# A change to a kernel

A Trainium2 kernel in raw Bass. Each change is traced through the code before it is run; then its result is given, and at the end why.

## The inputs

From the reference program:

~~~python
D_MODEL = 1024
BATCH = 1
SEQ = 256
DEPTH = 1
EPS = 1e-6
GDN_HEADS = 4
GDN_DK = 128
GDN_DV = 128
CONV_K = 4
CHUNK = 64
SWA_HEADS = 8
SWA_DH = 64
DILATED_BRANCHES = ((128, 1), (512, 4), (2048, 16))
SWA_BLOCK = 128
REL_BUCKETS = 32
REL_MAX_DIST = 2048
N_EXPERTS = 32
TOP_K = 4
D_FF = D_MODEL
SWIGLU_LIMIT = 7.0
SWIGLU_ALPHA = 1.702
MOE_BLOCK = 256
IN_WIDTHS = (GDN_HEADS * GDN_DK, GDN_HEADS * GDN_DK, GDN_HEADS * GDN_DV, GDN_HEADS * GDN_DV,
             GDN_HEADS, GDN_HEADS, SWA_HEADS * SWA_DH, SWA_HEADS * SWA_DH, SWA_HEADS * SWA_DH)
IN_DIM = sum(IN_WIDTHS)
CONV_DIM = 2 * GDN_HEADS * GDN_DK + GDN_HEADS * GDN_DV
MIX_WIDTH = GDN_HEADS * GDN_DV + SWA_HEADS * SWA_DH
kernel_name = 'hymba_gdn_dilated_swa_moe'
_drawn_inputs = setup_inputs
def setup_inputs(seed: int = 0) -> dict:
    key = jax.random.key(seed)
    ks = jax.random.split(key, 18)
    f32 = jnp.float32
    L = DEPTH
    nrm = jax.random.normal
    dt = jnp.exp(jax.random.uniform(ks[5], (L, GDN_HEADS), f32, math.log(1e-3), math.log(1e-1)))
    return {
        'x': nrm(ks[0], (BATCH, SEQ, D_MODEL), f32),
        'norm1_w': 1.0 + 0.05 * nrm(ks[1], (L, D_MODEL), f32),
        'w_in': nrm(ks[2], (L, D_MODEL, IN_DIM), f32) * D_MODEL ** -0.5,
        'conv_w': nrm(ks[3], (L, CONV_K, CONV_DIM), f32) * CONV_K ** -0.5,
        'a_log': jnp.log(jax.random.uniform(ks[4], (L, GDN_HEADS), f32, 1.0, 16.0)),
        'dt_bias': dt + jnp.log(-jnp.expm1(-dt)),
        'gdn_norm_w': 1.0 + 0.05 * nrm(ks[6], (L, GDN_DV), f32),
        'q_norm_w': 1.0 + 0.05 * nrm(ks[7], (L, SWA_DH), f32),
        'k_norm_w': 1.0 + 0.05 * nrm(ks[8], (L, SWA_DH), f32),
        'rel_bias': 0.5 * nrm(ks[9], (REL_BUCKETS, SWA_HEADS), f32),
        'w_out': nrm(ks[10], (L, MIX_WIDTH, D_MODEL), f32) * MIX_WIDTH ** -0.5,
        'norm2_w': 1.0 + 0.05 * nrm(ks[11], (L, D_MODEL), f32),
        'w_router': nrm(ks[12], (L, D_MODEL, N_EXPERTS), f32) * D_MODEL ** -0.5,
        'b_router': 0.01 * nrm(ks[13], (L, N_EXPERTS), f32),
        'w_gate_up': nrm(ks[14], (L, N_EXPERTS, D_MODEL, 2 * D_FF), f32) * D_MODEL ** -0.5,
        'b_gate_up': 0.01 * nrm(ks[15], (L, N_EXPERTS, 2 * D_FF), f32),
        'w_down': nrm(ks[16], (L, N_EXPERTS, D_FF, D_MODEL), f32) * D_FF ** -0.5,
        'b_down': 0.01 * nrm(ks[17], (L, N_EXPERTS, D_MODEL), f32),
    }
def setup_inputs(seed=0):
    import zlib
    import numpy as np
    out = dict(_drawn_inputs(seed))
    spreads = {}
    factors = {'k_norm_w': 4.171, 'b_gate_up': 8.0, 'b_down': 8.0}
    for name, (base, spread) in spreads.items():
        noise = np.random.default_rng([zlib.crc32(name.encode()), seed]).standard_normal(out[name].shape)
        drawn = base * np.exp(spread * noise) if base else spread * noise
        out[name] = __import__('jax').numpy.asarray(drawn.astype(out[name].dtype))
    for name, factor in factors.items():
        out[name] = (out[name] * factor).astype(out[name].dtype)
    return out
~~~

## The kernel

This version passes the check below. Parts that the changes do not touch are left out, as marked.

~~~python
import math
from contextlib import ExitStack
import concourse.bass as bass
import numpy as np
from concourse import mybir
ALU = mybir.AluOpType
ACT = mybir.ActivationFunctionType
AX_X = mybir.AxisListType.X
F32 = mybir.dt.float32
I32 = mybir.dt.int32
U32 = mybir.dt.uint32
P = 128
EPS = 1e-6
HG, DK = 4, 128
HS, DH = 8, 64
# ... lines 16 to 18 left out
N_EXP, TOP_K = 32, 4
# ... lines 20 to 41 left out
    table[bucket, np.arange(seq + P)] = 1.0
    table[REL_BUCKETS] = np.where(held > 0, np.log(np.maximum(held, 1)), MASKED)
    return table
# ... lines 45 to 53 stand in the diff
ORDER = attention_order()
PE_STAGES = {1, 2, 7, "K", 8, 9, 10, 11, "Q", 12, 13}
DVE_STAGES = PE_STAGES | {"E", "M", "N"}
ACT_STAGES = {7, "M", "N"}
# ... lines 58 to 64 left out
    for kind, t, s in ORDER:
# ... lines 66 to 75 left out
class Tally:
    def __init__(self, eng, sem):
        self.eng, self.sem, self.n = eng, sem, 0
    def mark(self, ins):
        ins.then_inc(self.sem, 1)
        self.n += 1
    def step(self, ins):
        self.mark(ins)
        self.eng.wait_ge(self.sem, self.n)
def hybrid_layer(nc, x, norm1_w, w_in, conv_w, a_log, dt_bias, gdn_norm_w, q_norm_w, k_norm_w,
                 rel_bias, w_out, norm2_w, w_router, b_router, w_gate_up, b_gate_up, w_down,
                 b_down, dist_table, out):
    S, D = x.shape[1], x.shape[2]
    T = S // P
    KT = D // P
# ... lines 91 to 93 left out
    MAXB = N_EXP + (S * TOP_K - N_EXP) // SLOTS + 1
# ... lines 95 to 97 left out
    with ExitStack() as ctx:
        def sb(name, shape, dt=F32):
            return ctx.enter_context(nc.sbuf_tensor(name, shape, dt))
        def sem(name):
            return ctx.enter_context(nc.semaphore(name))
        SLOT = 2048
        ZPAD, ZSWA, MATS = 12 * (S + 4), 3 * T * 512, 6 * 512
        store = sb("store", [P, 4 * SLOT + ZPAD + ZSWA + MATS + 12 * SLOT])
        REST = 4 * SLOT + ZPAD + ZSWA + MATS
        END = REST + 8 * SLOT
        SIDE = END + 2 * SLOT
        assert ZPAD + ZSWA + MATS >= 4 * SLOT + 1024
        flow = sb("flow", [P, T * D + 2 * SLOT + T * D + 12 * S])
        hx = flow[:, 0:T * D].rearrange("p (t d) -> p t d", t=T)
# ... lines 112 to 119 left out
        bias = store[:, SIDE:SIDE + SLOT].rearrange("p (h s) -> p h s", h=HS)
# ... lines 121 to 124 left out
        ident = sb("ident", [P, P])
        ones = sb("ones", [P, P])
        ucum = sb("ucum", [P, P])
        ustr = sb("ustr", [P, P])
# ... lines 129 to 132 left out
        col = sb("col", [P, 64])
# ... lines 134 to 136 left out
        oh4 = sb("oh4", [P, MAXB])
# ... lines 138 to 142 left out
        nrm = sb("nrm", [P, 8, 32])
# ... lines 144 to 147 left out
        hn = arena1
        xT = arena2
        hnT = conv[:, 0:HG].rearrange("p c s -> p (c s)").rearrange("p (k n) -> p k n", n=P)
# ... lines 151 to 155 left out
        mix_gdn, mix_swa = conv[:, HG:2 * HG], conv[:, 2 * HG:3 * HG]
# ... lines 157 to 159 left out
        MAT = [dict(N=mats[:, 3 * t + 0], L=mats[:, 3 * t + 1], A=mats[:, 3 * t + 2],
                    D=zpm[:, 3 * t + 0], E=zpm[:, 3 * t + 1], F=zpm[:, 3 * t + 2],
# ... lines 162 to 164 left out
        n_cols = MAT[0]["E"][:, 0:P].rearrange("p (g j) -> p g j", j=FINE)
        n_sq, t_sq = (MAT[0]["F"][0:BLOCKS, FINE * FINE * i:FINE * FINE * (i + 1)] for i in range(2))
        t_new = MAT[1]["E"][0:BLOCKS, 0:FINE * FINE]
        t_cols = MAT[1]["F"][:, 0:P].rearrange("p (g i) -> p g i", i=FINE)
# ... lines 169 to 171 left out
        wout = store[:, REST + 4 * SLOT:REST + 8 * SLOT].rearrange("p (k n) -> p k n", n=D)
        bgu = store[:, REST - 512:REST]
        cv = flow[:, 2 * T * D + 2 * SLOT:].rearrange("p (m n) -> p m n", n=512)
        pad, xgT, gt, up, sg, actT = (cv[:, m] for m in range(6))
        xgT_second = pad
        qk = qkT[:].rearrange("p a b s -> p (a b s)").rearrange("p (m n) -> p m n", n=512)
        actT_last, SGT_last, yb_last = pad, xgT[:, 0:S], sg
        yb = qk[:, 0]
# ... lines 180 to 185 stand in the diff
        SG = qk[:, 2, 0:T * 2 * SLOTS].rearrange("p (t s) -> p t s", t=T)
        RM = qk[:, 2, 256:256 + T * MAXB].rearrange("p (t b) -> p t b", t=T)
        GB = qk[:, 2, 256 + T * MAXB:256 + 2 * T * MAXB].rearrange("p (t b) -> p t b", t=T)
        r3 = qk[:, 3]
# ... lines 190 to 195 left out
        mask = [r3[:, 384 + 32 * t:416 + 32 * t] for t in range(T)]
# ... lines 197 to 209 left out
        bank = [ctx.enter_context(nc.psum_tensor(f"bank{i}", [P, 512], F32)) for i in range(8)]
# ... lines 211 to 230 left out
        w12_psum, w12_ready, wr_ready = sem("w12_psum"), sem("w12_ready"), sem("wr_ready")
# ... lines 232 to 245 left out
        n_ready, st_n, ld_n, t_ready, st_t, ld_t = (
            sem(n) for n in ("n_ready", "st_n", "ld_n", "t_ready", "st_t", "ld_t"))
        s_psum, s_max, p_exp, p_ready, pt_psum, pt_ready, o_psum, o_ready = (
# ... lines 249 to 254 stand in the diff
            sem(n) for n in ("cnt_psum", "nb_ready", "end_psum", "rank_psum", "rt_psum", "rt_ready", "tab_psum",
                             "tab_ready"))
        w_used = sem("w_used")
# ... lines 258 to 261 left out
        S_ready, SG_ready, oh_ready, SGT_psum, SGT_ready = (
            sem(n) for n in ("S_ready", "SG_ready", "oh_ready", "SGT_psum", "SGT_ready"))
# ... lines 264 to 270 left out
        seeded, cnt_read = sem("seeded"), sem("cnt_read")
        block = ctx.enter_context(nc.Block())
        win = w_in[0].rearrange("(k p) n -> p k n", p=P)
# ... lines 274 to 279 stand in the diff
        def slot_at(slot, odd=0):
            if slot < 4:
                return slot * SLOT + odd * 4 * SLOT
# ... lines 283 to 288 left out
        def heads(ap, h=HG):
            return ap.rearrange("p (h n) -> p h n", h=h)
        def wide(cols, n):
            return cols.unsqueeze(2).to_broadcast([cols.shape[0], cols.shape[1], n])
        def each_head(mask):
            return mask.unsqueeze(1).to_broadcast([P, HG, P])
        def h_rows(t, k):
            return hn[:, t, k * P:(k + 1) * P]
        def expert_tile(e_ap, tile):
            if tile < 4:
                half, m = divmod(tile, 2)
                src = w_gate_up[0][e_ap, half * 4 * P:(half + 1) * 4 * P, :]
                return src.rearrange("a (p m i) n -> p m (a i n)", p=P, m=2)[:, m]
            half = tile - 4
            src = w_down[0][e_ap, half * 4 * P:(half + 1) * 4 * P, :]
# ... lines 304 to 306 left out
        def expert_half(e_ap, half):
            src = w_gate_up[0][e_ap, half * 4 * P:(half + 1) * 4 * P, :]
# ... lines 309 to 313 left out
        def _(sp):
            sp.dma_start(hx[:, 0, :], x[0, 0:P, :]).then_inc(ld_x[0], 16)
            sp.dma_start(hx[:, 1, :], x[0, P:2 * P, :]).then_inc(ld_x[1], 16)
# ... lines 317 to 321 left out
            sp.dma_start(wba[:, :, 0:2 * HG], win[:, :, C_BA:C_BA + 2 * HG]).then_inc(ld_ba, 16)
# ... lines 323 to 352 left out
            sp.dma_start(wout, w_out[0].rearrange("(k p) n -> p k n", p=P)).then_inc(ld_wout, 16)
            for i in (3, 0, 1, 2):
                sp.wait_ge(z_psum, 2 * (3 if i == 3 else 4 + i) + 3)
                sp.dma_start(tile_dst(i), expert_tile(slice(0, 1), i)).then_inc(ld_tile[i], 16)
            sp.wait_ge(ld_tile[2], 16)
            sp.dma_start(tile_dst(2, 1), expert_tile(slice(1, 2), 2)).then_inc(ld_tile[2], 16)
            sp.dma_start(extra[:, D:], expert_tile(slice(1, 2), 4)[:, D:]).then_inc(ld_extra, 16)
            sp.wait_ge(s_psum, 6)
            sp.dma_start(wr, w_router[0].rearrange("(k p) e -> p k e", p=P)).then_inc(ld_wr, 16)
# ... lines 362 to 364 left out
            sp.dma_start(side[:, 0:SLOT], expert_tile(slice(1, 2), 3)[:, 0:SLOT]).then_inc(ld_side, 16)
            sp.wait_ge(o_psum, 6)
            sp.wait_ge(gdn_dve, DVE_DONE[1, 12])
            sp.dma_start(tile_dst(1, 1), expert_tile(slice(1, 2), 1)).then_inc(ld_tile[1], 16)
# ... lines 369 to 371 left out
            for c in range(2):
                rows = slice(2 * N_EXP + N_EXP * c, 3 * N_EXP + N_EXP * c)
                sp.dma_start(bdn[rows, :], b_down[0][:, c * 512:(c + 1) * 512]).then_inc(ld_moe, 16)
            sp.wait_ge(pt_psum, 6)
            sp.wait_ge(gdn_dve, DVE_DONE[1, "N"])
            sp.dma_start(side[:, SLOT:], expert_tile(slice(1, 2), 3)[:, SLOT:]).then_inc(ld_tile[3], 16)
            sp.wait_ge(gdn_psum, PE_DONE[1, 13])
            sp.dma_start(tile_dst(0, 1), expert_tile(slice(1, 2), 0)).then_inc(ld_tile[0], 16)
# ... lines 380 to 386 stand in the diff
            def load_down(m, e, off):
                for hf in range(2):
                    sp.wait_ge(wdn_used, 2 * m + (2 * off + hf - 1))
                    sp.dma_start(tile_dst(4 + hf), expert_tile(bass.ds(e, 1), 4 + hf)).then_inc(ld_tile[4 + hf], 16)
            def load_rows(m):
                for i in range(4):
                    sp.wait_ge(wgu_used, 4 * m + i - 3)
                    sp.wait_ge(ld_tile[i], 16 * m + 16)
                    sp.dma_start(tile_dst(i, (m + 1) % 2), expert_tile(slice(m + 1, m + 2), i)).then_inc(ld_tile[i], 16)
            def load_early():
                load_rows(1)
                sp.wait_ge(wdn_used, 1)
                sp.dma_start(tile_dst(4), expert_tile(slice(2, 3), 4)).then_inc(ld_tile[4], 16)
                sp.wait_ge(wdn_used, 2)
                sp.dma_start(tile_dst(5), expert_tile(slice(1, 2), 5)).then_inc(ld_tile[5], 16)
                load_rows(2)
                sp.wait_ge(wdn_used, 3)
                sp.dma_start(extra[:], expert_tile(slice(2, 3), 5)).then_inc(ld_extra, 16)
                sp.wait_ge(wdn_used, 4)
                sp.dma_start(tile_dst(5), expert_tile(slice(3, 4), 5)).then_inc(ld_tile[5], 16)
                load_rows(3)
                sp.wait_ge(wdn_used, 5)
                sp.dma_start(tile_dst(4), expert_tile(slice(3, 4), 4)).then_inc(ld_tile[4], 16)
# ... lines 410 to 448 left out
            dst, src = [tile_dst(i, odd) for i in range(2)], [expert_tile(bass.ds(e_last, 1), 4 + i) for i in range(2)]
            sp.wait_ge(wgu_used, 4 * three_less + 6)
            for i, f in enumerate(END_PIECES):
                half, last = f // 4, (END_PIECES + (KT,))[i + 1] - f
                c = slice(f % 4 * D, (f % 4 + last) * D)
                sp.dma_start(dst[half][:, c], src[half][:, c]).then_inc(ld_end[i], 16)
            for t in range(T):
                sp.wait_ge(out_left, t + 1)
                sp.dma_start(out[0, t * P:(t + 1) * P, 0:512], hx[:, t, 0:512]).then_inc(st_out, 16)
# ... lines 458 to 521 left out
        def _(act):
# ... lines 523 to 530 left out
            for t in range(T):
                act.wait_ge(ld_x[t], 16)
                st.step(act.activation(junk[:, t, :], hx[:, t, :], ACT.Square, accum_out=nrm[:, 0, t:t + 1]))
                xs.mark(act.activation(nrm[:, 1, t:t + 1], nrm[:, 0, t:t + 1], ACT.Sqrt, bias=col[:, 0:1],
                                       scale=1.0 / D))
# ... lines 536 to 544 left out
            for dst, src in small:
                act.dma_start(dst, src).then_inc(ld_small, 16)
            z = Tally(act, z_evac)
            def evac(u):
                act.wait_ge(z_psum, {1: 1, 0: 2}.get(u, u + 1))
                src = bank[z_bank(u)]
# ... lines 551 to 560 left out
            def flip(u):
# ... lines 562 to 564 left out
                z.mark(act.activation(qkT[:, a, :, t * P:(t + 1) * P],
                                      heads(bank[z_bank(f"f{u}")][:]), ACT.Copy,
                                      scale=col[:, 17 + a:18 + a]))
# ... lines 568 to 573 left out
            def square(u):
                act.wait_ge(silu_ready, si.n)
                v = conv[:, CONV_AT[u]:CONV_AT[u] + 2, :].rearrange("p c s -> p (c s)")
                l2q.mark(act.activation(L2_SQ[u - 1], v, ACT.Square))
# ... lines 578 to 599 left out
            Tally(act, k_logs).mark(act.activation(gd[:, 3], gd[:, 3], ACT.Ln, bias=col[:, 0:1]))
            silu(3)
            square(3)
            evac(4)
            act.wait_ge(k_folded, 2)
            da.mark(act.activation(gd[:, 2], gd[:, 4], ACT.Exp, scale=-1.0))
# ... lines 606 to 612 left out
            square(4)
            evac(5)
            evac(6)
            silu(5)
# ... lines 617 to 640 stand in the diff
                                        hx[:, t, :].rearrange("q (h p i) -> q h i p", h=2, i=4), ACT.Copy,
                                        scale=nrm[:, 1, 2 + t:3 + t]))
            def exps(t):
                act.wait_ge(lg_max, t + 1)
                le.mark(act.activation(ex[t], lg[t][:, 0:N_EXP], ACT.Exp, bias=nrm[:, 7, t:t + 1]))
            def fetch_table(func):
                st.step(act.activation(nrm[:, 0, 8:9], col[:, 2:3], func))
            for kind, a, s in ORDER:
# ... lines 649 to 653 left out
                elif kind == "n":
                    act.wait_ge(swa_ss, 4)
                    Tally(act, swa_root).mark(act.activation(nrm[:, 3], nrm[:, 2], ACT.Sqrt,
                                                                 bias=col[:, 0:1], scale=1.0 / DH))
                elif kind == "f":
                    flip(a)
                elif kind == "gdn":
# ... lines 661 to 664 left out
                    elif s == "N":
                        act.wait_ge(gdn_dve, DVE_DONE[a, "M"])
                        gdn.mark(act.activation(nrm[:, 6, 4 * a:4 * a + 4], nrm[:, 5, 4 * a:4 * a + 4],
                                                ACT.Sqrt, scale=1.0 / DK))
                    elif s in ACT_STAGES:
                        X, Y = stage_banks(a, s)
                        act.wait_ge(gdn_psum, PE_DONE[a, s])
                        gdn.mark(act.copy(m["N"], X[:]))
                elif kind == "S":
# ... lines 674 to 676 left out
                    for h in range(n):
                        w = 512 // n
                        pe_.mark(act.activation(sc[:, g % 2, h * w:(h + 1) * w], sc[:, g % 2, h * w:(h + 1) * w],
                                                ACT.Exp, bias=nrm[:, 4, 8 * (g % 2) + h:8 * (g % 2) + h + 1],
                                                accum_out=nrm[:, 4, 16 + 8 * (g % 2) + h:17 + 8 * (g % 2) + h]))
                elif kind == "T":
                    act.wait_ge(pt_psum, a + 1)
                    if a >= 2:
                        act.wait_ge(o_psum, a - 1)
                    pr.mark(act.copy(pt[:, a % 2], bank[7][:]))
# ... lines 687 to 692 stand in the diff
            h_sums(1)
            h_normed(1)
            exps(1)
# ... lines 696 to 702 stand in the diff
                act.activation(sg, gt, ACT.Sigmoid, scale=ALPHA).then_inc(sig_ready, 1)
            def evacuate(b):
                act.wait_ge(SGT_psum, b + 1)
                act.copy(SGT, bank[7][:, 0:S]).then_inc(SGT_ready, 1)
            def window(b):
                at8 = act.value_load(win_at[0:1, bass.ds(b, 1)], min_val=0, max_val=KT * S * TOP_K)
                act.wait_ge(wgu_used, 4 * b)
                act.copy(xgT.rearrange("p (i h s) -> p i h s", i=4, h=2),
                         flow[:, bass.ds(at8, KT * SLOTS)].rearrange("p (s h i) -> p i h s", h=2, i=4)
                         ).then_inc(xgT_ready, 1)
            def output(b, src, dst=yb):
                act.wait_ge(wdn_used, 2 * b + 2)
                act.copy(dst, src[:]).then_inc(y_ready, 1)
# ... lines 716 to 755 left out
            act.copy(SGT_last, bank[6][:, 0:S]).then_inc(SGT_ready, 1)
            output(two_less, bank[7])
            output(two_less + 1, bank[5], yb_last)
            for t in range(T):
                act.wait_ge(acc_done, 2 * t + 2)
                act.copy(hx[:, t, 512:D], bank[H_BANK[2 * t + 1]][:]).then_inc(out_right, 1)
                act.wait_ge(out_right, t + 1)
                act.dma_start(out[0, t * P:(t + 1) * P, 512:D], hx[:, t, 512:D]).then_inc(st_right, 16)
        @block.vector
        def _(dve):
# ... lines 766 to 813 left out
            def picked_sums(first, dst):
                dve.wait_ge(l2_psum, first + 2)
                src = bank[L2_BANK[first]][:, P * first:P * first + S].rearrange("p (n i) -> p n i", i=N_EXP)
# ... lines 817 to 864 left out
            for t in range(T):
                dve.wait_ge(gcrow_psum, t + 1)
                for h in range(HG):
                    c, row = slice(h * P, (h + 1) * P), bank[t][:, h * P:(h + 1) * P]
                    dve.scalar_tensor_tensor(out=MAT[t]["N"][:, c], in0=row, scalar=gd[:, 11, t, h:h + 1],
# ... lines 870 to 872 left out
                    last = dve.scalar_tensor_tensor(out=MAT[t]["A"][:, c], in0=row, scalar=gd[:, 5, t, h:h + 1],
# ... lines 874 to 879 left out
            st.step(dve.tensor_scalar(gd[:, 9], gd[:, 9], EPS, EPS * DK * DK, ALU.add, ALU.mult))
            dve.wait_ge(dec_act, 6)
            gdn, ss, sn = Tally(dve, gdn_dve), Tally(dve, swa_ss), Tally(dve, swa_normed)
# ... lines 883 to 900 stand in the diff
                st.step(dve.max(top[t], lg[t][:, 0:N_EXP]))
                st.step(dve.memset(top[t][:, TOP_K:8], -LOWEST))
                st.step(dve.match_replace(left[t], top[t], lg[t], LOWEST))
                mr.mark(dve.tensor_scalar(mask[t], left[t][:, 0:N_EXP], 1e38, None, ALU.is_gt))
                st.mark(dve.tensor_scalar(gone[t], left[t][:, 0:N_EXP], 1e38, -ABSENT, ALU.is_gt, ALU.mult))
                lm.step(dve.tensor_scalar(nrm[:, 7, t:t + 1], top[t][:, 0:1], -1.0, None, ALU.mult))
            def place(t):
                dve.wait_ge(rank_psum, t + 1)
                st.step(dve.scalar_tensor_tensor(out=rm[t], in0=bank[5][:, 32 * t:32 * t + N_EXP], scalar=ABSENT,
                                                 in1=gone[t], op0=ALU.add, op1=ALU.add))
# ... lines 911 to 913 left out
            def shares(t):
                dve.wait_ge(lg_exp, t + 1)
                st.step(dve.tensor_tensor(share[t], ex[t], mask[t], ALU.mult))
                st.step(dve.reduce_sum(nrm[:, 7, 2 + t:3 + t], share[t], AX_X))
                st.step(dve.reciprocal(nrm[:, 7, 4 + t:5 + t], nrm[:, 7, 2 + t:3 + t]))
# ... lines 919 to 936 left out
            for kind, a, s in ORDER:
                if kind == "z":
                    if 8 <= a <= 10:
                        u = a - 8
                        dve.wait_ge(swa_sq, u + 1)
                        ss.mark(dve.reduce_sum(nrm[:, 2, 8 * u:8 * u + 8], heads(sc[:, u % 2], HS), AX_X))
                    continue
                if kind == "n":
                    dve.wait_ge(swa_sq, 4)
                    ss.mark(dve.reduce_sum(nrm[:, 2, 24:32], heads(sc[:, 1], HS), AX_X))
                    dve.wait_ge(swa_root, 1)
                    st.step(dve.reciprocal(nrm[:, 3], nrm[:, 3]))
                    for u in range(2 * T):
# ... lines 950 to 966 stand in the diff
                    Tally(dve, wr_ready).mark(dve.tensor_tensor(wr, wr, wide(w12[:, KT:2 * KT], N_EXP), ALU.mult))
                    continue
                if kind == "G":
# ... lines 970 to 973 left out
                    continue
                if kind == "M":
                    place(a)
                    continue
                if kind == "gdn":
# ... lines 979 to 987 left out
                        gdn.mark(dve.tensor_tensor(m["A"], Y[:], m["A"], ALU.mult))
# ... lines 989 to 1002 left out
                        gdn.mark(dve.tensor_copy(m["D"], Y[:]))
                    elif s == "K":
                        st.step(dve.tensor_tensor(heads(m["I"]), heads(Y[:]), wide(gd[:, 10, t], P), ALU.mult))
                        gdn.mark(dve.tensor_tensor(m["H"], m["H"], m["I"], ALU.subtract))
                    elif s == 8:
                        st.step(dve.tensor_copy(m["F"], Y[:]))
# ... lines 1009 to 1013 left out
                            st.mark(dve.tensor_tensor(heads(m["I"]), heads(Y[:]), wide(gd[:, 8, t], P), ALU.mult))
                        gdn.mark(dve.tensor_tensor(m["E"], X[:], m["V"], ALU.add))
                    elif s == 11:
                        gdn.mark(dve.tensor_tensor(m["E"], Y[:], m["V"], ALU.add))
# ... lines 1018 to 1021 left out
                            st.step(dve.tensor_copy(m["F"], Y[:]))
                            gdn.mark(dve.tensor_copy(m["D"], X[:]))
                        else:
                            st.step(dve.tensor_tensor(heads(m["F"]), heads(Y[:]), wide(gd[:, 7, t], P), ALU.mult))
                            gdn.mark(dve.tensor_tensor(m["D"], X[:], m["F"], ALU.add))
                    elif s == "M":
                        dve.wait_ge(gdn_act, ACT_DONE[t, "M"])
# ... lines 1029 to 1031 left out
                    elif s == "N":
                        dve.wait_ge(gdn_act, ACT_DONE[t, "N"])
                        dve.wait_ge(gsilu, 1)
                        st.step(dve.reciprocal(nrm[:, 6, 4 * t:4 * t + 4], nrm[:, 6, 4 * t:4 * t + 4]))
                        st.step(dve.tensor_tensor(heads(m["D"]), heads(m["D"]), wide(nrm[:, 6, 4 * t:4 * t + 4], P),
                                                  ALU.mult))
                        gdn.mark(dve.tensor_tensor(m["D"], m["D"], gate[:, t], ALU.mult))
# ... lines 1039 to 1044 left out
                if kind == "S":
# ... lines 1046 to 1049 left out
                    for r in range(2):
# ... lines 1051 to 1053 left out
                        else:
                            o_ = heads(sc[:, g % 2], 4)[:, r:4:2, :]
                            i_ = swa_s[r][:, 0:S].rearrange("p (h j) -> p h j", h=2)
                            b_ = bias[:, 4 * g + r:4 * g + 4:2, P:2 * P]
                        st.step(dve.tensor_tensor(o_, i_, b_, ALU.add))
                    c0 = 8 * (g % 2)
                    st.step(dve.reduce_max(nrm[:, 4, c0:c0 + n], heads(sc[:, g % 2], n), AX_X))
                    sm.mark(dve.tensor_scalar(nrm[:, 4, c0:c0 + n], nrm[:, 4, c0:c0 + n], -1.0, None, ALU.mult))
                elif kind == "P":
# ... lines 1063 to 1065 left out
                    st.step(dve.reciprocal(nrm[:, 4, c0:c0 + n], nrm[:, 4, c0:c0 + n]))
                    v = heads(sc[:, g % 2], n)
                    pr.mark(dve.tensor_tensor(v, v, wide(nrm[:, 4, c0:c0 + n], 512 // n), ALU.mult))
                else:
                    dve.wait_ge(o_psum, g + 1)
                    if g >= 2:
                        orr.mark(dve.tensor_copy(mix_swa[:, g - 2, P:2 * P], bank[7][:, 0:P]))
                    else:
                        orr.mark(dve.tensor_copy(mix_swa[:, 2 * g:2 * g + 2, 0:P],
# ... lines 1075 to 1082 stand in the diff
            Tally(dve, cnt_read).mark(dve.tensor_copy(cnt, bank[4][0:N_EXP, 64:65]))
            fr = Tally(dve, first_ready), Tally(dve, xgT_ready)
            def turned_rows(b, half):
                dve.wait_ge(xgT_psum, half + 1)
                fr[half].mark(dve.tensor_tensor((xgT_second if b else xgT).rearrange("p (i h s) -> p i h s", i=4, h=2)[:, :, half],
                                                heads(bank[FIRST_BANK[half]][:])[:, :, SLOTS * b:SLOTS * (b + 1)],
# ... lines 1089 to 1093 left out
            def counts():
# ... lines 1095 to 1097 left out
                st.step(dve.tensor_scalar(within, ones[0:N_EXP, :], cnt, float(SLOTS), ALU.mult, ALU.min))
                Tally(dve, counts_ready).mark(dve.scalar_tensor_tensor(out=beyond, in0=ones[0:N_EXP, :], scalar=cnt,
# ... lines 1100 to 1142 left out
            def sorted_rows(chunk):
                for i, half in enumerate((1, 0) if isinstance(chunk, int) and chunk == 1 else (0, 1)):
# ... lines 1145 to 1147 left out
                    src, w2 = heads(bank[6 - half][:]), wide(w2p[:, 4 * half:4 * half + 4], P)
# ... lines 1149 to 1241 left out
            for t in range(T):
                dve.wait_ge(acc_done, 2 * t + 1)
                dve.tensor_copy(hx[:, t, 0:512], bank[H_BANK[2 * t]][:]).then_inc(out_left, 1)
        @block.tensor
        def _(pe):
            mm, tp = pe.matmul, pe.transpose
# ... lines 1248 to 1280 left out
            def unit(u, ks=range(KT), cs=(0, 1)):
                if ks[0] or cs[0]:
                    dst = bank[z_bank(u)]
                elif u in LATE_UNITS:
                    take_shared(("z", u, None))
                    dst = bank[z_bank(u)]
                else:
                    dst = ring_bank(u)
# ... lines 1289 to 1312 left out
            def first_unit():
                dst, w = bank[z_bank(1)], piece(0)
# ... lines 1315 to 1363 left out
            for t in range(T):
                pe.wait_ge(ug_ready, HG * (t + 1))
                gr.mark(mm(bank[t][:], ones[:], ug[:, t, :], start=True, stop=True))
# ... lines 1367 to 1375 left out
            kT = lambda t, h: conv[:, HG + h, t * P:(t + 1) * P]
            qT = lambda t, h: conv[:, h, t * P:(t + 1) * P]
            vT = lambda t, h: conv[:, 2 * HG + h, t * P:(t + 1) * P]
            hp = Tally(pe, h_psum)
            def project(i, ks):
                t, hf = divmod(i, 2)
                for k in ks:
                    lhsT = mix_gdn[:, k] if k < HG else mix_swa[:, k - HG]
# ... lines 1384 to 1389 stand in the diff
                    rows = slice(2 * N_EXP + N_EXP * hf, 3 * N_EXP + N_EXP * hf)
                    mm(bank[H_BANK[2 * t + hf]][:], gT[t][rows, :], bdn[rows, :], start=False, stop=False,
                       skip_group_check=True)
            ht, lp, rk = (Tally(pe, q) for q in (hT_psum, lg_psum, rank_psum))
            def turn(i):
                t, q = divmod(i, 2)
                pe.wait_ge(h_ready, i + 1)
                if i == 1:
# ... lines 1398 to 1429 stand in the diff
                    ins = mm(bank[FIRST_BANK[k // 4]][:, c:c + P], h_rows(t, k), SEL[t],
                             start=t == 0 and k % 4 == 0, stop=t == T - 1, skip_group_check=True)
                return ins
            for kind, a, s in ORDER:
                if kind in "yz":
# ... lines 1435 to 1438 left out
                        unit(a, range(KT // 2 if halved else 0, KT))
                    continue
                if kind == "H":
# ... lines 1442 to 1449 stand in the diff
                    continue
                if kind in "snwARGPJ":
                    continue
                if kind == "f":
                    pe.wait_ge(swa_normed, a + 1)
                    dst = ring_bank(f"f{a}")
                    for c in range(4):
                        ins = tp(dst[:, c * P:(c + 1) * P], zswa[:, a, c * P:(c + 1) * P], ident[:])
                    qt.mark(ins)
                    continue
                if kind == "W":
# ... lines 1461 to 1463 left out
                        pe.wait_ge(gdn_dve, DVE_DONE[0, 12])
                    if a == 1:
                        pe.wait_ge(gdn_dve, DVE_DONE[0, 13])
# ... lines 1467 to 1475 stand in the diff
                    hp.mark(project(a, range(HG)))
                    continue
                if kind == "gdn" and s not in PE_STAGES:
                    continue
                if kind == "gdn":
# ... lines 1481 to 1492 left out
                    def product(dst, lhsT, rhs, start=True, stop=True):
# ... lines 1494 to 1557 left out
                elif kind == "T":
                    pe.wait_ge(p_ready, g + 1)
                    take_shared((kind, g, None))
                    for c in range(4):
                        ins = tp(bank[7][:, c * P:(c + 1) * P], sc[:, g % 2, c * P:(c + 1) * P], ident[:])
                    pp.mark(ins)
                else:
# ... lines 1565 to 1573 left out
                    else:
                        for i in range(4):
                            h, r = 4 * g + i, i % 2
                            ins = mm(bank[7][DH * r:DH * (r + 1), (i // 2) * P:(i // 2 + 1) * P],
                                     zswa[:, 4, h * DH:(h + 1) * DH], pt[:, g % 2, i * P:(i + 1) * P],
# ... lines 1579 to 1598 stand in the diff
                gather(1, range(4 * half, 4 * half + 4)).then_inc(xgT_psum, 1)
            def offsets():
                before = ustr[0:N_EXP, 0:N_EXP]
                pe.wait_ge(first_ready, 2)
                pe.wait_ge(xgT_ready, 2)
                pe.wait_ge(counts_ready, 1)
                mm(bank[6][:, 96:96 + 2 * N_EXP], within, ustr[0:N_EXP, 0:2 * N_EXP], start=True, stop=False,
                   skip_group_check=True)
                Tally(pe, off_psum).mark(mm(bank[6][:, 128:128 + N_EXP], beyond, before, start=False, stop=True,
                                            skip_group_check=True))
# ... lines 1609 to 1621 left out
            def combine(final=False, ts=range(T)):
                turned, y = (SGT_last, yb_last) if final else (SGT, yb)
                for t in ts:
                    for hf in range(2):
                        last = mm(bank[H_BANK[2 * t + hf]][:], turned[SLOTS * hf:SLOTS * (hf + 1), t * P:(t + 1) * P],
                                  y[SLOTS * hf:SLOTS * (hf + 1), :], start=False, stop=False,
                                  skip_group_check=True)
# ... lines 1629 to 1708 left out
            def turns(b, chunk=None):
# ... lines 1710 to 1716 left out
            def down(b, half, last_at=None):
                last = last_at is not None
                dst, turned = (bank[5], actT_last) if last else (bank[7], actT)
# ... lines 1720 to 1859 left out
~~~

## The check

Each version is built for the chip and then run in the instruction-level simulator with its race detector on. The run must end, and the outputs must be finite and agree with the reference within bounds. A version can fail by a data race, a semaphore race, a deadlock, NaN or inf, wrong values, a read of memory that it has not written, or a refusal by the build. The simulator fills memory that was never written with NaN and refuses most reads of bytes that still belong to an earlier tile.

## Change 1, to the kernel above

~~~diff
--- before.py
+++ after.py
@@ -45,9 +45,9 @@
 RING = [1, 0, *range(2, 12), "f0", "f1", "f2", "f3"]
 LATE_UNITS = {12: 7, 13: 4, 14: 4}
 def attention_order():
-    text = ("z7 01 11 y8 y9 y10 z8 J0 12 z9 02 1E y11 0E 07 z10 n0 17 z11 f0 f1 f2 08 f3 y12 S0 z12 09 P0 S1 "
+    text = ("01 11 z7 y8 y9 y10 z8 J0 12 z9 02 1E y11 0E 07 z10 n0 17 z11 f0 f1 f2 08 f3 y12 S0 z12 09 P0 S1 "
             "0A y13 T0 P1 0B O0 z13 S2 0Q T1 y14 P2 0C O1 S3 1K 0M T2 P3 z14 s0 S4 O2 18 T3 P4 W0 0N T4 19 O3 "
-            "0D 1A O4 S5 P5 1B W1 T5 1Q O5 1C X0 X1 W2 w0 1M A0 1N H0 H1 1D R0 L0 W3 G0 M0 X2")
+            "0D 1A O4 S5 P5 1B W1 T5 1Q O5 1C X0 X1 W2 w0 1M A0 1N H0 H1 1D R0 L0 W3 F0 X2 G0 M0")
     names = {str(i): i for i in range(10)} | {"A": 10, "B": 11, "C": 12, "D": 13} | {c: c for c in "EKMNQ"}
     return [("gdn", int(w[0]), names[w[1]]) if w[0] in "01" else (w[0], int(w[1:]), None)
             for w in text.split()]
@@ -180,6 +180,7 @@
         wr = yb[:, 0:KT * N_EXP].rearrange("p (k e) -> p k e", e=N_EXP)
         bdn = store[:, REST - 1024:REST - 512]
         SGT = qk[:, 1, 0:S]
+        lg_parts = qk[:, 1, 0:P]
         SEL = [qk[:, 1, S:S + P], rows_sel[:]]
         chosen = SEL
         oh_cur = qk[:, 1, S + T * SLOTS:S + T * SLOTS + SLOTS]
@@ -249,6 +250,7 @@
             sem(n) for n in ("s_psum", "s_max", "p_exp", "p_ready", "pt_psum", "pt_ready", "o_psum", "o_ready"))
         h_psum, h_ready, h_sq, h_rstd, hn_ready, hT_psum, hT_left, hT_right = (
             sem(n) for n in ("h_psum", "h_ready", "h_sq", "h_rstd", "hn_ready", "hT_psum", "hT_left", "hT_right"))
+        parts_ready = sem("parts_ready")
         lg_psum, lg_max, lg_exp, mask_ready, gates_ready, gT_psum, gT_ready = (
             sem(n) for n in ("lg_psum", "lg_max", "lg_exp", "mask_ready", "gates_ready", "gT_psum", "gT_ready"))
         cnt_psum, nb_ready, end_psum, rank_psum, rt_psum, rt_ready, tab_psum, tab_ready = (
@@ -274,6 +276,8 @@
         PIECES = [512, 0, 1024, C_SWA, C_SWA + 512, C_SWA + 1024, C_GATE]
         CONV_AT = {1: 4, 2: 6, 3: 0, 4: 2, 5: 8, 6: 10}
         H_BANK, TURN_BANK, FIRST_BANK = [1, 0, 2, 3], [6, 7, 7, 6], [6, 7]
+        zeroed = sem("zeroed")
+        LAST_BANK = [bank[3][:, 0:S], bank[1][:, 0:S]]
         L2_SQ = [sc[:, 0], sc[:, 1], a1m[:, 2], a1m[:, 3]]
         L2_BANK = [2, 2, 4, 4]
         l2_picked = store[:, END:END + S]
@@ -380,7 +384,7 @@
             sp.dma_start(extra[:, 0:D], expert_tile(slice(1, 2), 4)[:, 0:D]).then_inc(ld_extra, 16)
             sp.wait_ge(w_used, 1)
             sp.dma_start(tile_dst(5), expert_tile(slice(0, 1), 5)).then_inc(ld_tile[5], 16)
-            sp.wait_ge(h_psum, 2 * T)
+            sp.wait_ge(h_psum, 2 * T + 1)
             sp.dma_start(tile_dst(4), expert_tile(slice(0, 1), 4)).then_inc(ld_tile[4], 16)
             def expert_of(b):
                 return sp.value_load(nbl[0:1, bass.ds(b, 1)], min_val=0, max_val=N_EXP - 1)
@@ -617,24 +621,29 @@
             silu(6)
             gdn, pe_, pr = Tally(act, gdn_act), Tally(act, p_exp), Tally(act, pt_ready)
             gs, hs, hl, hnr, le = (Tally(act, q) for q in (gsilu, h_sq, hT_left, hn_ready, lg_exp))
-            def square_half(t, hf):
-                act.wait_ge(h_ready, 2 * t + hf + 1)
-                c = slice(hf * 512, (hf + 1) * 512)
-                st.step(act.activation(hn[:, t, c], hx[:, t, c], ACT.Square,
-                                       accum_out=nrm[:, 0, 2 * t + hf:2 * t + hf + 1]))
+            def square(t, c, added, into):
+                act.wait_ge(h_ready, added)
+                st.step(act.activation(hn[:, t, c], hx[:, t, c], ACT.Square, accum_out=nrm[:, 0, into:into + 1]))
+            def mean_so_far(of, into, bias):
+                st.step(act.activation(nrm[:, 0, into:into + 1], nrm[:, 0, of:of + 1], ACT.Identity, bias=bias,
+                                       scale=1.0 / D))
             def h_left(t):
                 act.wait_ge(hT_psum, 2 * t + 1)
                 if t:
                     act.wait_ge(lg_psum, t)
                 hl.mark(act.copy(hnT[:, 0:4], heads(bank[TURN_BANK[2 * t]][:])))
             def h_sums(t):
-                square_half(t, 0)
-                st.step(act.activation(nrm[:, 0, 4 + t:5 + t], nrm[:, 0, 2 * t:2 * t + 1], ACT.Identity,
-                                       bias=col[:, 0:1], scale=1.0 / D))
+                square(t, slice(0, 512), 2 * t + 1, 2 * t)
+                mean_so_far(2 * t, 4 + t, col[:, 0:1])
                 h_left(t)
-                square_half(t, 1)
+                if t == 0:
+                    square(t, slice(512, D), 2, 1)
+                else:
+                    square(t, slice(512, 768), 4, 6)
+                    mean_so_far(6, 7, nrm[:, 0, 5:6])
+                    square(t, slice(768, D), 5, 3)
                 hs.mark(act.activation(nrm[:, 1, t:t + 1], nrm[:, 0, 2 * t + 1:2 * t + 2], ACT.Sqrt,
-                                       bias=nrm[:, 0, 4 + t:5 + t], scale=1.0 / D))
+                                       bias=nrm[:, 0, 4 + 3 * t:5 + 3 * t], scale=1.0 / D))
             def h_normed(t):
                 act.wait_ge(h_rstd, t + 1)
                 hnr.mark(act.activation(hn[:, t, :].rearrange("q (h i p) -> q h i p", h=2, i=4),
@@ -687,6 +696,9 @@
                 elif kind == "R":
                     h_sums(a)
                     h_normed(a)
+                elif kind == "F":
+                    act.wait_ge(lg_psum, 1)
+                    Tally(act, parts_ready).mark(act.copy(lg_parts, bank[4][:, P:2 * P]))
                 elif kind == "G":
                     exps(a)
                     fetch_table(ACT.Sqrt)
@@ -696,7 +708,7 @@
             fetch_table(ACT.Sigmoid)
             for i in range(2 * T):
                 t, hf = divmod(i, 2)
-                act.wait_ge(h_ready, i + 1)
+                act.wait_ge(h_ready, 5)
                 act.copy(bank[H_BANK[i]][:], hx[:, t, 512 * hf:512 * (hf + 1)]).then_inc(seeded, 1)
             def gated(b):
                 act.wait_ge(g_min, b + 1)
@@ -883,18 +895,16 @@
             sm, pr, orr = Tally(dve, s_max), Tally(dve, p_ready), Tally(dve, o_ready)
             hr, hrt, hrr, lm, mr = (Tally(dve, q) for q in (h_ready, hT_right, h_rstd, lg_max, mask_ready))
             sr = Tally(dve, S_ready)
-            def h_add(t):
-                for hf in range(2):
-                    dve.wait_ge(h_psum, 2 * t + hf + 1)
-                    v = hx[:, t, hf * 512:(hf + 1) * 512]
-                    hr.mark(dve.tensor_tensor(v, bank[H_BANK[2 * t + hf]][:], v, ALU.add))
-            def h_right(t):
-                dve.wait_ge(hT_psum, 2 * t + 2)
-                hrt.mark(dve.tensor_copy(hnT[:, 4:8], heads(bank[TURN_BANK[2 * t + 1]][:])))
+            def h_add(t, c, summed, src):
+                dve.wait_ge(h_psum, summed)
+                hr.mark(dve.tensor_tensor(hx[:, t, c], src, hx[:, t, c], ALU.add))
+            def h_right(turns, ks, src):
+                dve.wait_ge(hT_psum, turns)
+                hrt.mark(dve.tensor_copy(hnT[:, ks], src.rearrange("p (h n) -> p h n", n=P)))
             def router(t):
                 dve.wait_ge(h_sq, t + 1)
                 hrr.step(dve.reciprocal(nrm[:, 1, 2 + t:3 + t], nrm[:, 1, t:t + 1]))
-                dve.wait_ge(lg_psum, t + 1)
+                dve.wait_ge(lg_psum, t + 2)
                 st.step(dve.scalar_tensor_tensor(out=lg[t][:, 0:N_EXP], in0=bank[4][:, 32 * t:32 * t + N_EXP],
                                                  scalar=nrm[:, 1, 2 + t:3 + t], in1=brt[:],
                                                  op0=ALU.mult, op1=ALU.add))
@@ -950,17 +960,20 @@
                         sn.mark(dve.tensor_tensor(heads(zswa[:, u], HS), heads(zswa[:, u], HS),
                                                   wide(nrm[:, 3, 8 * u:8 * u + 8], DH), ALU.mult))
                     continue
-                if kind in "syfWXLTR":
+                if kind in "syfWXLTRF":
                     continue
                 if kind == "J":
                     invert_blocks()
                     continue
                 if kind == "A":
-                    h_add(a)
+                    h_add(0, slice(0, 512), 1, bank[H_BANK[0]][:])
+                    h_add(0, slice(512, D), 2, bank[H_BANK[1]][:])
+                    dve.wait_ge(h_ready, 1)
+                    Tally(dve, zeroed).mark(dve.memset(LAST_BANK[1], 0.0))
                     continue
                 if kind == "H":
                     if a % 2:
-                        h_right(a // 2)
+                        h_right(2, slice(4, 8), bank[TURN_BANK[1]][:])
                     continue
                 if kind == "w":
                     dve.wait_ge(ld_wr, 16)
@@ -1075,8 +1088,11 @@
                                                  bank[7][:, 0:S].rearrange("p (q i) -> p q i", q=2)))
             dve.tensor_copy(oh_cur, oh4[:, 0:1].to_broadcast([P, SLOTS])).then_inc(oh_ready, 1)
             st.mark(dve.memset(minus_one, -1.0))
-            h_add(1)
-            h_right(1)
+            h_add(1, slice(0, 512), 3, bank[H_BANK[2]][:])
+            h_add(1, slice(512, 768), 4, LAST_BANK[0])
+            h_right(4, slice(4, 6), bank[TURN_BANK[3]][:, 0:S])
+            h_add(1, slice(768, D), 5, LAST_BANK[1])
+            h_right(5, slice(6, 8), bank[3][:, S:2 * S])
             router(1)
             place(1)
             dve.wait_ge(cnt_psum, 1)
@@ -1384,6 +1400,12 @@
                     last = mm(bank[H_BANK[i]][:], lhsT[:, t * P:(t + 1) * P],
                               wout[:, k, hf * 512:(hf + 1) * 512], start=k == HG, stop=k == HG - 1)
                 return last
+            def last_quarter(q, ks):
+                for k in ks:
+                    lhsT = mix_gdn[:, k] if k < HG else mix_swa[:, k - HG]
+                    ins = mm(LAST_BANK[q], lhsT[:, P:2 * P], wout[:, k, 512 + S * q:512 + S * (q + 1)],
+                             start=k == HG and q == 0, stop=k == HG - 1, skip_group_check=q == 1)
+                return ins
             def add_mixture(t):
                 pe.wait_ge(gT_ready, t + 1)
                 for hf in range(2):
@@ -1398,32 +1420,44 @@
                     pe.wait_ge(o_ready, 6)
                 elif i == 2:
                     pe.wait_ge(hT_right, 1)
-                elif i == 3:
-                    pe.wait_ge(hT_left, 1)
                 for k in range(4):
                     c = (4 * q + k) * P
                     ins = tp(bank[TURN_BANK[i]][:, k * P:(k + 1) * P], hx[:, t, c:c + P], ident[:])
                 ht.mark(ins)
-            def logits(t, half):
-                if half == 0:
-                    pe.wait_ge(wr_ready, 1)
-                    if t:
-                        pe.wait_ge(S_ready, t)
-                pe.wait_ge(hT_right if half else hT_left, t + 1)
-                for k in range(4 * half, 4 * half + 4):
-                    ins = mm(bank[4][:, 32 * t:32 * t + N_EXP], hnT[:, k], wr[:, k, :],
-                             start=k == 0, stop=k == KT - 1)
-                if half:
+            def turn_quarter(q, dst):
+                pe.wait_ge(h_ready, 4 + q)
+                if q == 0:
+                    pe.wait_ge(hT_left, 1)
+                for i in range(2):
+                    c = 512 + S * q + i * P
+                    ins = mm(dst[:, i * P:(i + 1) * P], hx[:, 1, c:c + P], ident[:], start=q == 0, stop=True,
+                             is_transpose=True, skip_group_check=True)
+                ht.mark(ins)
+            def logit_parts():
+                pe.wait_ge(wr_ready, 1)
+                pe.wait_ge(hT_left, 1)
+                pe.wait_ge(hT_right, 1)
+                for k in range(KT):
+                    c = N_EXP * (k % 4)
+                    ins = mm(bank[4][c:c + N_EXP, P:2 * P], wr[:, k, :], hnT[:, k], start=k < 4, stop=k >= 4)
+                lp.mark(ins)
+            def logits(ks):
+                if ks[0] == 0:
+                    pe.wait_ge(hT_left, 2)
+                    pe.wait_ge(S_ready, 1)
+                else:
+                    pe.wait_ge(hT_right, 2 + (ks[0] - 4) // 2)
+                for k in ks:
+                    ins = mm(bank[4][:, 32:32 + N_EXP], hnT[:, k], wr[:, k, :], start=k == 0, stop=k == KT - 1)
+                if ks[-1] == KT - 1:
                     lp.mark(ins)
             def ranks(t):
-                pe.wait_ge(mask_ready, t + 1)
                 if t == 0:
                     pe.wait_ge(gdn_dve, DVE_DONE[1, 13])
-                ins = mm(bank[5][:, 32 * t:32 * t + N_EXP], ustr[:], mask[t], start=t == 0, stop=True,
-                         skip_group_check=True)
-                if t == 0:
-                    ins = mm(bank[5][:, 32:64], ones[:], mask[0], start=False, stop=False, skip_group_check=True)
-                rk.mark(ins)
+                else:
+                    mm(bank[5][:, 32:64], ones[:], mask[0], start=True, stop=False)
+                pe.wait_ge(mask_ready, t + 1)
+                rk.mark(mm(bank[5][:, 32 * t:32 * t + N_EXP], ustr[:], mask[t], start=t == 0, stop=True))
             def gather(t, ks=range(KT)):
                 for k in ks:
                     c = (k % 4) * P
@@ -1442,8 +1476,11 @@
                     turn(a)
                     continue
                 if kind == "L":
-                    logits(a, 0)
-                    logits(a, 1)
+                    logit_parts()
+                    continue
+                if kind == "F":
+                    pe.wait_ge(parts_ready, 1)
+                    lp.mark(mm(bank[4][:, 0:N_EXP], lg_parts, oh4[:, 0:N_EXP], start=True, stop=True))
                     continue
                 if kind == "M":
                     ranks(a)
@@ -1467,9 +1504,12 @@
                     if a == 2:
                         pe.wait_ge(o_ready, 6)
                         pe.wait_ge(s_max, 6)
-                    ins = project(a, range(HG, KT))
-                    if a == 3:
-                        Tally(pe, w_used).mark(ins)
+                    if a < 3:
+                        project(a, range(HG, KT))
+                    else:
+                        last_quarter(0, range(HG, KT))
+                        pe.wait_ge(zeroed, 1)
+                        Tally(pe, w_used).mark(last_quarter(1, range(HG, KT)))
                     continue
                 if kind == "X":
                     pe.wait_ge(gdn_dve, DVE_DONE[a // 2, 13])
@@ -1579,20 +1619,22 @@
                                      start=True, stop=True)
                     op.mark(ins)
             pe.wait_ge(gdn_dve, DVE_DONE[1, 13])
-            project(3, range(2))
+            hp.mark(last_quarter(0, range(HG)))
             turn(2)
-            hp.mark(project(3, range(2, HG)))
-            logits(1, 0)
-            turn(3)
-            logits(1, 1)
-            pe.wait_ge(S_ready, 1)
+            last_quarter(1, range(2))
+            turn_quarter(0, bank[TURN_BANK[3]][:, 0:S])
+            logits(range(4))
+            hp.mark(last_quarter(1, range(2, HG)))
             pe.wait_ge(hn_ready, 1)
-            gather(0, range(5))
+            gather(0, range(4, 7))
+            turn_quarter(1, bank[3][:, S:2 * S])
+            logits(range(4, 6))
+            logits(range(6, KT))
+            gather(0, (7, *range(4)))
             ranks(1)
             for t in range(T):
                 ins = mm(bank[4][0:N_EXP, 64:65], mask[t], ones[:, 0:1], start=t == 0, stop=t == T - 1)
             Tally(pe, cnt_psum).mark(ins)
-            gather(0, range(5, KT))
             pe.wait_ge(hn_ready, T)
             pe.wait_ge(S_ready, T)
             for half in range(2):
~~~

### Trace

1. Hunks in diff order.
 - ORDER moves z7 behind 01 and 11; the tail becomes "W3 F0 X2 G0 M0".
 - `lg_parts` names qk[:, 1, 0:128].
 - Semaphores `parts_ready` and `zeroed` are added, and LAST_BANK is bank 3 and bank 1, columns 0:256.
 - SP waits for h_psum 5.
 - ACT: `square` is redefined, `h_sums` is quartered for t=1, kind F copies bank 4, and seeding waits for h_ready 5.
 - DVE: `h_add`, `h_right`, the router count, and a memset of bank 1.
 - PE: `last_quarter`, `turn_quarter`, `logit_parts`, `logits`, `ranks`, F, W3 and the tail.

2. h_psum counts. X0, X1 and X2 give 1, 2, 3; `hp.mark(last_quarter(0, range(HG)))` gives 4; `hp.mark(last_quarter(1, range(2, HG)))` gives 5. DVE waits for 1, 2, 3, 4, 5 in that order, so h_ready goes 1..5. SP's `2 * T + 1` is 5, after the last read of wout k 0..3. `w_used` is marked after k 4..7 of both quarters, so the tile 5 load is still behind every read of that half. Counts agree.

3. Bank 1 as an accumulator. Is quarter 1 summed over stale data? Project 0 filled all 512 columns of bank 1 with start at k=4, so their written-bits are set. DVE reads the bank in the first add, waits for h_ready 1, then memsets columns 0:256 to zero. W3 waits for `zeroed` 1 before `last_quarter(1, ...)`, whose start is always false. Each matmul adds onto zero; the PSUM page of the Trainium skill names 0 as the safe seed. VectorE may write fp32 there. The second add reads bank 0 and does not touch it.

4. Bank 3 shared by a sum and a transpose. `last_quarter(0)` starts at k=4, clearing the bank's bits and then setting columns 0:256. `turn_quarter(1)` writes 256:512 with start false, where the bits are clear, so it overwrites. Could PE write while DVE reads columns 0:256? It waits for h_ready 5, and the reader was h_ready 4. Closed by that wait.

5. hT counts. Turns 0, 1, 2 give 1, 2, 3 and the quarters give 4, 5. ACT's `h_left(1)` waits for 3 and reads bank 7. DVE waits for 4 (bank 6, hnT 4:6) and 5 (bank 3, hnT 6:8). hT_right goes 1, 2, 3; `2 + (ks[0] - 4) // 2` gives 2 for k=4 and 3 for k=6. Column starts 512 and 768 match hnT slots 4 and 6. The bank 6 quarter waits for hT_left 1; bank 7 for turn 2 waits for hT_right 1.

6. lg_psum counts. `logit_parts` marks 1, F marks 2, the second token tile's logits mark 3. `router(t)` waits for t+2, so 2 and 3. ACT's F waits for 1, and `h_left(1)` also for 1, which covers the read of hnT 0:4. DVE overwrites hnT 4:8 after router(0)'s wait for 2.

7. Parts arithmetic. For k=0..3, rows 32k..32k+31 of bank 4, columns 128:256, start; k=4..7 add and stop. Output starts 0, 32, 64, 96 are legal column tiles, and zero regions are per quadrant, so the four groups stay separate. ACT copies [128, 128] to `lg_parts`; PE then forms lg_parts.T @ oh4[:, 0:32]. This gives token by expert if oh4[p, e] is 1 where p mod 32 equals e. The lines filling oh4 are left out. Its name, its 128 partitions, the fixed experts of the first blocks, and `oh4[:, 0:1]` copied to `oh_cur` without a wait right after the loop agree with a constant made early. MAXB is at least 33, so the slice fits.

8. Does `lg_parts` trample live q data? The last scores are earlier on PE than `logit_parts`, whose completion ACT awaits. SGT reuses the bytes only after SGT_psum, from PE after F. SEL[0] begins at column 256.

9. Deadlock around R0 and F0. ACT's `h_normed(0)` waits for h_rstd 1 before ACT reaches F. DVE's router(0) marks h_rstd before waiting for lg_psum 2, so ACT proceeds, parts_ready rises and PE's F runs. X2 needs DVE's 1D, which precedes G0 on DVE. M0 on PE waits for a mask DVE makes after F. No cycle.

10. Tail by hand. PE: h_psum 4; turn 2 after h_ready 3; half of quarter 1; turn_quarter 0 after h_ready 4; logits 0..3 after hT_left 2 and S_ready 1. S_ready 1 stands after place(0), so router(0) has finished reading bank 4. Then h_psum 5. Gather k=4 starts bank 7, already read by `h_left(1)`; k=0 starts bank 6 only after hT_right 2. `ranks(1)` starts bank 5 after S_ready 1, hence after place(0) read it; start clears bits, not the old data, and the ones and ustr products sum in 32:64.

11. Sums of squares. For t=1: column 2 to 5, then 6 with bias 5 to 7, then 3 under the root with bias `4 + 3 * t` = 7. For t=0 the bias is 4. All but the root are stepped. `square(1..4)` calls stand before the redefinition in the printed lines; hidden `evac` is not guessed at.

12. Seeding. Could ACT write bank 3 while DVE's last `h_right` reads it, since both follow h_ready 5? Before seeding, ACT runs `exps(1)`, waiting for lg_max 2; that follows lg_psum 3, whose matmul waited for hT_right 3. Closed. Later matmuls there use start false: columns 256:512 hold bits from fp32 transposes, which the PSUM page says do set them, so the seed is added to rather than overwritten.

13. Moving z7 after 01 and 11 swaps only PE's order; unit numbering and RING order stay. The `take_shared` body is left out.

14. Forecast: a pass. The riskiest new access is the transpose into bank 3 beside a live sum and under the later seed; `pe.wait_ge(h_ready, 4 + q)` and the hT_right 3 wait close it. What remains open is the hidden filling of oh4 and the unseen bank sharing.

Verdict before the run: it passes the check (chance of passing: 77 in 100).

### Result

The version passed the check. It also gave the right result on a Trainium2 chip.

## Why change 1 passed

A near version failed with a data race:

~~~text
PsumBankConflict: PSUM bank conflict (core 0): DVE READ(bank3) and the earlier PE WRITE(bank3) both use PSUM bank 3, partitions 0-31, and nothing orders them: the earlier instruction is PE instruction #472 and engine DVE is only synchronized with PE instructions through #466.
Prior Instruction I-3443 :  PE Matmult out=[dt.float32@bank3_set+256:[[512, 128], [1, 256]]] in=[dt.float32@store_set+27440:[[42032, 128], [1, 256]], dt.float32@flow_set+9600:[[11264, 128], [1, 128]]] start_tensor_calc=False stop_tensor_calc=False tile_size=(128, 128) tile_position=(0, 0) 
[cut]
~~~

From that version to this one (the hunks that bear on the fault; 6 others are left out):

~~~diff
--- before.py
+++ after.py
@@ -277,4 +277,6 @@
         CONV_AT = {1: 4, 2: 6, 3: 0, 4: 2, 5: 8, 6: 10}
         H_BANK, TURN_BANK, FIRST_BANK = [1, 0, 2, 3], [6, 7, 7, 6], [6, 7]
+        zeroed = sem("zeroed")
+        LAST_BANK = [bank[3][:, 0:S], bank[1][:, 0:S]]
         L2_SQ = [sc[:, 0], sc[:, 1], a1m[:, 2], a1m[:, 3]]
         L2_BANK = [2, 2, 4, 4]
@@ -894,9 +896,7 @@
             hr, hrt, hrr, lm, mr = (Tally(dve, q) for q in (h_ready, hT_right, h_rstd, lg_max, mask_ready))
             sr = Tally(dve, S_ready)
-            def h_add(t, c, summed):
+            def h_add(t, c, summed, src):
                 dve.wait_ge(h_psum, summed)
-                i, v = 2 * t + c.start // 512, hx[:, t, c]
-                src = bank[H_BANK[i]][:, c.start % 512:c.start % 512 + c.stop - c.start]
-                hr.mark(dve.tensor_tensor(v, src, v, ALU.add))
+                hr.mark(dve.tensor_tensor(hx[:, t, c], src, hx[:, t, c], ALU.add))
             def h_right(turns, ks, src):
                 dve.wait_ge(hT_psum, turns)
@@ -967,6 +967,8 @@
                     continue
                 if kind == "A":
-                    h_add(0, slice(0, 512), 1)
-                    h_add(0, slice(512, D), 2)
+                    h_add(0, slice(0, 512), 1, bank[H_BANK[0]][:])
+                    h_add(0, slice(512, D), 2, bank[H_BANK[1]][:])
+                    dve.wait_ge(h_ready, 1)
+                    Tally(dve, zeroed).mark(dve.memset(LAST_BANK[1], 0.0))
                     continue
                 if kind == "H":
@@ -1087,9 +1089,9 @@
             dve.tensor_copy(oh_cur, oh4[:, 0:1].to_broadcast([P, SLOTS])).then_inc(oh_ready, 1)
             st.mark(dve.memset(minus_one, -1.0))
-            h_add(1, slice(0, 512), 3)
-            h_add(1, slice(512, 768), 4)
+            h_add(1, slice(0, 512), 3, bank[H_BANK[2]][:])
+            h_add(1, slice(512, 768), 4, LAST_BANK[0])
             h_right(4, slice(4, 6), bank[TURN_BANK[3]][:, 0:S])
-            h_add(1, slice(768, D), 5)
-            h_right(5, slice(6, 8), bank[5][:, S:2 * S])
+            h_add(1, slice(768, D), 5, LAST_BANK[1])
+            h_right(5, slice(6, 8), bank[3][:, S:2 * S])
             router(1)
             place(1)
@@ -1397,7 +1399,12 @@
                     lhsT = mix_gdn[:, k] if k < HG else mix_swa[:, k - HG]
                     last = mm(bank[H_BANK[i]][:], lhsT[:, t * P:(t + 1) * P],
-                              wout[:, k, hf * 512:(hf + 1) * 512], start=k == HG,
-                              stop=k == (HG - 1 if i < 3 else KT - 1))
+                              wout[:, k, hf * 512:(hf + 1) * 512], start=k == HG, stop=k == HG - 1)
                 return last
+            def last_quarter(q, ks):
+                for k in ks:
+                    lhsT = mix_gdn[:, k] if k < HG else mix_swa[:, k - HG]
+                    ins = mm(LAST_BANK[q], lhsT[:, P:2 * P], wout[:, k, 512 + S * q:512 + S * (q + 1)],
+                             start=k == HG and q == 0, stop=k == HG - 1, skip_group_check=q == 1)
+                return ins
             def add_mixture(t):
                 pe.wait_ge(gT_ready, t + 1)
@@ -1424,5 +1431,6 @@
                 for i in range(2):
                     c = 512 + S * q + i * P
-                    ins = tp(dst[:, i * P:(i + 1) * P], hx[:, 1, c:c + P], ident[:])
+                    ins = mm(dst[:, i * P:(i + 1) * P], hx[:, 1, c:c + P], ident[:], start=q == 0, stop=True,
+                             is_transpose=True, skip_group_check=True)
                 ht.mark(ins)
             def logit_parts():
@@ -1497,7 +1505,10 @@
                         pe.wait_ge(o_ready, 6)
                         pe.wait_ge(s_max, 6)
-                    ins = project(a, range(HG, KT))
-                    if a == 3:
-                        Tally(pe, w_used).mark(ins)
+                    if a < 3:
+                        project(a, range(HG, KT))
+                    else:
+                        last_quarter(0, range(HG, KT))
+                        pe.wait_ge(zeroed, 1)
+                        Tally(pe, w_used).mark(last_quarter(1, range(HG, KT)))
                     continue
                 if kind == "X":
@@ -1609,10 +1620,4 @@
                     op.mark(ins)
             pe.wait_ge(gdn_dve, DVE_DONE[1, 13])
-            def last_quarter(q, ks):
-                for k in ks:
-                    ins = mm(bank[H_BANK[3]][:, S * q:S * (q + 1)], mix_gdn[:, k, P:2 * P],
-                             wout[:, k, 512 + S * q:512 + S * (q + 1)], start=False, stop=False,
-                             skip_group_check=True)
-                return ins
             hp.mark(last_quarter(0, range(HG)))
             turn(2)
@@ -1623,5 +1628,5 @@
             pe.wait_ge(hn_ready, 1)
             gather(0, range(4, 7))
-            turn_quarter(1, bank[5][:, S:2 * S])
+            turn_quarter(1, bank[3][:, S:2 * S])
             logits(range(4, 6))
             logits(range(6, KT))
~~~

The easiest break is the second token tile's right half, which DVE now adds in two quarters while PE is still summing. In the near version both quarters sat in bank 3, as `bank[H_BANK[3]][:, S * q:S * (q + 1)]`. DVE waited only for quarter 0 (`h_psum` 4), then read bank 3, while PE went on to write columns 256:512.

The message names that write: `bank3_set+256`, 256 wide, PE #472, with DVE synchronized through #466. Four transposes of `turn(2)` and two matmuls after #466 give #472, so it is likely `last_quarter(1, range(2))` at k=1. The DVE read is not printed; it is likely `h_add(1, slice(512, 768), 4)`.

The deciding rule is the message's bank conflict. The PSUM page of the Trainium skill agrees: a TensorE write against a VectorE read in one bank and quadrant collides even at disjoint columns.

`LAST_BANK = [bank[3][:, 0:S], bank[1][:, 0:S]]` moves quarter 1 to bank 1. Its start-false sum is safe because `dve.memset(LAST_BANK[1], 0.0)` follows DVE's read of bank 1, and PE runs `pe.wait_ge(zeroed, 1)` first. The last transposes return to bank 3 only after `pe.wait_ge(h_ready, 4 + q)` reaches 5, one past the add that read that bank.

The trace in hindsight. The forecast was right. Steps 3 and 4 decided it: the zeroed bank 1, and bank 3 entered again only at `h_ready` 5. Neither says that quarter 1's matmuls run during DVE's read of bank 3, which is why they need another bank; the near run shows that pair.

Step 11 is false in "`square(1..4)` calls stand before the redefinition in the printed lines": only `square(3)` and `square(4)` are printed.

Step 7 rested on the unprinted filling of `oh4`, step 10 on the unprinted mark of `S_ready`, and step 13 on `take_shared`. The pass settles these for this input, in the simulator and in the chip run reported.

To carry over. When a PSUM sum is split so that one part is read while PE computes the other, check that the parts lie in different banks or quadrants, and that any return to the bank and quadrant read waits for that read.
